# A change to a kernel

A Trainium2 kernel in raw Bass. Each change is traced through the code before it is run; then its result is given, and at the end why.

## The inputs

From the reference program:

~~~python
D_MODEL = 1024
BATCH = 1
SEQ = 512
DEPTH = 1
CHUNK = 64
N_META = 16
D_CONV = D_MODEL // 4
CONV_WIDTH = 31
N_Q_HEADS = 8
N_KV_HEADS = 2
HEAD_DIM = 64
D_ATTN = N_Q_HEADS * HEAD_DIM
D_KV = N_KV_HEADS * HEAD_DIM
WINDOW = 128
N_PREV_CHUNKS = WINDOW // CHUNK - 1
N_HGRN_HEADS = 4
HGRN_DIM = 64
D_HGRN = N_HGRN_HEADS * HGRN_DIM
D_MIX = D_CONV + D_ATTN + D_HGRN
IN_SPLITS = (2 * D_CONV, D_ATTN, D_KV, D_KV, D_HGRN, D_HGRN, D_HGRN, D_HGRN)
D_IN_PROJ = 2 * D_CONV + D_ATTN + 2 * D_KV + 4 * D_HGRN
N_GROUPS = 4
EXPERTS_PER_GROUP = 8
N_EXPERTS = N_GROUPS * EXPERTS_PER_GROUP
TOP_K = 2
D_EXPERT = D_MODEL // 4
EPS = 1e-6
kernel_name = "hymba_chunked_conv_swa_hgrn2_hmoe"
_drawn_inputs = setup_inputs
def setup_inputs(seed: int = 0) -> dict:
    key = jax.random.key(seed)
    ks = jax.random.split(key, 24)
    def n(k, shape, scale):
        return scale * jax.random.normal(k, shape, jnp.float32)
    return {
        "x": n(ks[0], (BATCH, SEQ, D_MODEL), 1.0),
        "meta_tokens": n(ks[1], (N_META, D_MODEL), 1.0),
        "mix_norm": 1.0 + n(ks[2], (DEPTH, D_MODEL), 0.02),
        "w_in": n(ks[3], (DEPTH, D_MODEL, D_IN_PROJ), D_MODEL ** -0.5),
        "conv_dw_w": n(ks[4], (DEPTH, CONV_WIDTH, D_CONV), CONV_WIDTH ** -0.5),
        "conv_dw_b": n(ks[5], (DEPTH, D_CONV), 0.02),
        "conv_ln_g": 1.0 + n(ks[6], (DEPTH, D_CONV), 0.02),
        "conv_ln_b": n(ks[7], (DEPTH, D_CONV), 0.02),
        "attn_sinks": n(ks[8], (DEPTH, N_Q_HEADS), 0.5),
        "hgrn_lb_logits": n(ks[9], (DEPTH, D_HGRN), 0.5),
        "hgrn_norm_g": 1.0 + n(ks[10], (DEPTH, D_HGRN), 0.02),
        "w_out": n(ks[11], (DEPTH, D_MIX, D_MODEL), D_MIX ** -0.5),
        "ffn_norm": 1.0 + n(ks[12], (DEPTH, D_MODEL), 0.02),
        "w_router_group": n(ks[13], (DEPTH, D_MODEL, N_GROUPS), D_MODEL ** -0.5),
        "b_router_group": n(ks[14], (DEPTH, N_GROUPS), 0.01),
        "w_router_expert": n(ks[15], (DEPTH, D_MODEL, N_EXPERTS), D_MODEL ** -0.5),
        "b_router_expert": n(ks[16], (DEPTH, N_EXPERTS), 0.01),
        "w_exp_gate": n(ks[17], (DEPTH, N_EXPERTS, D_MODEL, D_EXPERT), D_MODEL ** -0.5),
        "w_exp_up": n(ks[18], (DEPTH, N_EXPERTS, D_MODEL, D_EXPERT), D_MODEL ** -0.5),
        "w_exp_down": n(ks[19], (DEPTH, N_EXPERTS, D_EXPERT, D_MODEL), D_EXPERT ** -0.5),
        "final_norm": 1.0 + n(ks[20], (D_MODEL,), 0.02),
    }
def setup_inputs(seed=0):
    import zlib
    import numpy as np
    out = dict(_drawn_inputs(seed))
    spreads = {}
    factors = {'conv_ln_g': 9.369,
     'conv_ln_b': 3.949,
     'attn_sinks': 15.319,
     'hgrn_norm_g': 11.845,
     'b_router_group': 11.442,
     'b_router_expert': 12.745,
     'final_norm': 8.67,
     'ffn_norm': 2.673}
    for name, (base, spread) in spreads.items():
        noise = np.random.default_rng([zlib.crc32(name.encode()), seed]).standard_normal(out[name].shape)
        drawn = base * np.exp(spread * noise) if base else spread * noise
        out[name] = __import__('jax').numpy.asarray(drawn.astype(out[name].dtype))
    for name, factor in factors.items():
        out[name] = (out[name] * factor).astype(out[name].dtype)
    return out
~~~

## The kernel

This version passes the check below. Parts that the changes do not touch are left out, as marked.

~~~python
import numpy as np
import concourse.bass as bass
from concourse import mybir
from collections import namedtuple
from contextlib import ExitStack
F32 = mybir.dt.float32
I32 = mybir.dt.int32
U32 = mybir.dt.uint32
ALU = mybir.AluOpType
ACT = mybir.ActivationFunctionType
AX = mybir.AxisListType.X
P = 128
D = 1024
KT = D // P
SEQ = 512
NT = SEQ // P
META = 16
# ... lines 18 to 42 left out
def rows_plan():
    first = [("early", c, [(2 * c + n, ROWS_A * n, ROWS_A) for n in range(2)]) for c in range(EARLY)]
    rest = [("late" if c else "picked", AT_REST + c, [(p, ROWS_B * n, ROWS_B) for n, p in enumerate(ps)]) for c, ps in enumerate(REST)]
    heavy = [("late", p - RING, [(p, 0, 64), (p, 64, 64)]) for p in range(RING, AT_MID)]
    mixed = [("late", HEAVY + m, [(p, 0, 64), (AT_LIGHT + m, 64, 32)] + ([(AT_LIGHT2 + m, 96, 32)] if AT_LIGHT2 + m < NE else []))
             for m, p in enumerate([SLOTS, *range(AT_MID, AT_LIGHT)])]
    plan = [first[0], rest[0], first[1], rest[1], first[2]]
    for i, m in enumerate(mixed):
# ... lines 51 to 62 left out
for _i, (_, _, _blocks) in enumerate(PLAN):
    for _n, (_p, _row, _size) in enumerate(_blocks):
        BLOCKS.append(Block(USE.index(_p), _i, _size, _row, _n == 0, _n + 1 == len(_blocks)))
LAST_OF = [max(n for n, k in enumerate(BLOCKS) if k.s == s) for s in range(NE)]
END_OF = [max(n for n, k in enumerate(BLOCKS) if k.i == i) for i in range(len(PLAN))]
AHEAD = END_OF[1] + 1
KIND = [k for k, _, _ in PLAN]
GATHERED = [i for i, k in enumerate(KIND) if k != "picked"]
PICKED = KIND.index("picked")
def buffer_of(i):
    return GATHERED.index(i) % XS
# ... lines 74 to 77 left out
C_A, C_GATE, C_Q, C_K, C_V = 0, 256, 512, 1024, 1152
C_HQ, C_HF, C_HI, C_HG = 1280, 1536, 1792, 2048
D_IN = 2304
K_ID = 0
K_ONE = K_ID + P
K_EPS = K_ONE + P
K_FIRST = K_EPS + 1
K_TRI = K_FIRST
# ... lines 86 to 97 left out
def shape_constants():
# ... lines 99 to 107 left out
    for n, h in enumerate(LEVELS):
# ... lines 109 to 127 left out
def trunk(nc, x, meta_tokens, mix_norm, w_in, conv_dw_w, conv_dw_b, conv_ln_g, conv_ln_b, attn_sinks,
          hgrn_norm_g, w_out, ffn_norm, w_router_group, b_router_group, w_router_expert,
          b_router_expert, w_exp_gate, w_exp_up, w_exp_down, final_norm, table, normed, expert_out, resid, out):
    ctx = ExitStack()
    with ctx:
# ... lines 133 to 136 left out
        bank = [ctx.enter_context(nc.psum_tensor(f"bank{i}", [P, 512], F32)) for i in range(8)]
        area_w = sb("area_w", [P, KT * D_IN])
        area_x = sb("area_x", [P, NT * D])
        cst = sb("cst", [P, K_ALL])
        cols = sb("cols", [P, 78])
# ... lines 142 to 155 left out
        w_in_sb = area_w[:, :].rearrange("p (k n) -> p k n", k=KT)
        w_out_sb = area_w[:, 0:KT * D].rearrange("p (k n) -> p k n", k=KT)
        xs = area_x[:, :].rearrange("p (j d) -> p j d", j=NT)
        hT = area_h[:, :].rearrange("p (k t) -> p k t", k=KT)
        mixT = area_m[:, :].rearrange("p (k t) -> p k t", k=KT)
        TT = META + SEQ
# ... lines 162 to 181 left out
        meta_x = zt_flat[0:META, 0:D]
# ... lines 183 to 187 left out
        hgrn_cols = [w_in_sb[:, k, C_HQ:C_HQ + 1024] for k in range(3, 7)]
        k2 = hgrn_cols[0].rearrange("p (c i e) -> p c i e", c=NC_, i=2)
        k2m = w_in_sb[:, 7, D_IN - 128:].rearrange("p (i e) -> p i e", i=2)
# ... lines 191 to 210 left out
        ident = cst[:, K_ID:K_ID + P]
        eps = cst[:, K_EPS:K_EPS + 1]
        one = cst[:, K_ONE:K_ONE + 1]
        ss, rstd = stat[:, 0:5], stat[:, 5:10]
        d_cst, d_rest, d_par, d_meta, d_sink = sem("d_cst"), sem("d_rest"), sem("d_par"), sem("d_meta"), sem("d_sink")
        d_x = [sem(f"d_x{j}") for j in range(NT)]
        d_win = [sem(f"d_win{i}") for i in range(8)]
        d_wout = [sem("d_wout0"), sem("d_wout1")]
        d_resid = sem("d_resid")
        rstd_ready = sem("rstd_ready"); xn_ready = sem("xn_ready")
        par_T = sem("par_T"); cols_ready = sem("cols_ready")
        xT_done = sem("xT_done"); metaT = sem("metaT"); hT_v = sem("hT_v"); hT_a = sem("hT_a")
        product = sem("product"); evac = sem("evac"); glu_done = sem("glu_done")
# ... lines 224 to 262 left out
        idx_es, idx_eg = (cut(cols, EARLY).bitcast(I32) for _ in range(2))
        early_row, placed = (cut(cols, 2 * ET).rearrange("p (k j) -> p k j", k=2) for _ in range(2))
        beyond_early = cut(cols, SLOTS)
# ... lines 266 to 277 left out
        both = cut(cst, NT * NE).rearrange("p (j n) -> p j n", j=NT)
# ... lines 279 to 302 left out
        wr_ready = sem("wr_ready"); counts = sem("counts"); order_in = sem("order_in"); ordered = sem("ordered")
        tables = sem("tables"); picks = sem("picks"); ranks = sem("ranks"); match = sem("match"); slots = sem("slots"); routed = sem("routed"); rest_in = sem("rest_in")
        d_gu = [sem(f"d_gu{i}") for i in range(RING)]; d_dn = [sem(f"d_dn{i}") for i in range(RING)]; d_spill = sem("d_spill")
        d_xg = [sem(f"d_xg{i}") for i in range(XS)]; d_sc = [sem(f"d_sc{i}") for i in range(2)]
        xT_made = sem("xT_made"); xT_lo = sem("xT_lo"); xT_hi = sem("xT_hi")
        gu_done = sem("gu_done"); sg_ready = sem("sg_ready"); act_ready = sem("act_ready")
        aT_made = sem("aT_made"); aT_ready = sem("aT_ready"); dn_done = sem("dn_done"); y_lo = sem("y_lo"); y_hi = sem("y_hi")
        nstep = sem("nstep"); first_sum = sem("first_sum")
        m_free = sem("m_free"); m_w = sem("m_w"); m_col = sem("m_col"); m_xg = sem("m_xg")
        m_xT = sem("m_xT"); m_xTa = sem("m_xTa"); m_xTv = sem("m_xTv"); m_gu = sem("m_gu"); m_sg = sem("m_sg"); m_act = sem("m_act")
        m_aT = sem("m_aT"); m_aTr = sem("m_aTr"); m_down = sem("m_down"); m_ylo = sem("m_ylo"); m_yhi = sem("m_yhi"); m_sc = sem("m_sc")
        summed = sem("summed"); ostat = sem("ostat"); o_ready = sem("o_ready"); d_out = sem("d_out")
        passed = sem("passed")
        PROD = (["gate0", "gate1", "a0", "a1", "hq0", "hq1", "hg0", "hg1", "hf0", "hf1", "k",
                 "v0", "v1", "v2", "v3", "vm"])
        WITH_META = ["gate0", "gate1", "a0", "a1", "hf0", "hf1", "k"]
        COL = {"gate0": C_GATE, "gate1": C_GATE + P, "a0": C_A, "a1": C_A + P, "hq0": C_HQ, "hq1": C_HQ + P,
               "hg0": C_HG, "hg1": C_HG + P, "hf0": C_HF, "hf1": C_HF + P, "k": C_K}
        LOADS = [(C_GATE, 256), (C_A, 256), (C_HQ, 256), (C_HG, 256), (C_HF, 256), (C_K, 256), (C_HI, 256), (C_Q, 512)]
        LOAD_OF = {"gate": 0, "a": 1, "hq": 2, "hg": 3, "hf": 4, "k": 5, "v": 6}
        EVAC = [n for n in PROD if n not in ("a0", "a1")]
        def made(n):
            return PROD.index(n) + 1
        def taken(n):
            return EVAC.index(n) + 1
        HALF = TT // 2
        ONE_BANK = {"hq0": 6, "hq1": 7, "hg0": 6, "hg1": 7, "v0": 2, "v1": 3, "v2": 0, "v3": 1, "vm": 2}
        def banks_of(n):
            if n in WITH_META:
                first_bank = 2 * (WITH_META.index(n) % 3)
                return [first_bank, first_bank + 1]
            return [ONE_BANK[n]]
        def pbank(n):
# ... lines 336 to 341 stand in the diff
            sp.dma_start(w_gate_up[slot][:, 1], of(w_exp_up).rearrange("(p k) n -> p k n", k=KT)).then_inc(d, 16)
        def load_gate_up(sp, of, slot, d):
            load_gate(sp, of, slot, d)
            load_up(sp, of, slot, d)
        def load_down(sp, of, slot, d):
            sp.dma_start(w_down[slot], of(w_exp_down).rearrange("(f p) n -> p f n", f=2)).then_inc(d, 16)
        def mixer_sync(sp):
# ... lines 349 to 358 stand in the diff
                sp.dma_start(w_out_sb[:, :, i * 512:(i + 1) * 512], wo_v[:, :, i * 512:(i + 1) * 512]).then_inc(d_wout[i], 16)
            sp.wait_ge(g_done, 14)
            sp.dma_start(xs, x[0].rearrange("(j p) d -> p j d", p=P)).then_inc(d_resid, 16)
            def of(s_):
                return lambda w: w[0, s_]
            sp.wait_ge(y_h, 2)
            load_gate_up(sp, of(0), 0, d_gu[0])
            load_gate_up(sp, of(2), 2, d_gu[2])
            load_down(sp, of(2), 2, d_dn[2])
            load_gate(sp, of(3), 3, d_gu[3])
            load_down(sp, of(3), 3, d_dn[3])
            sp.wait_ge(y_a, 2 * NT)
            load_gate_up(sp, of(1), 1, d_gu[1])
            load_down(sp, of(1), 1, d_dn[1])
            load_up(sp, of(3), 3, d_gu[3])
            sp.wait_ge(wr_ready, 1)
            load_gate_up(sp, of(4), 4, d_gu[4])
            load_down(sp, of(4), 4, d_dn[4])
            sp.wait_ge(oproj, 2 * NT)
            load_down(sp, of(0), 0, d_dn[0])
            load_gate_up(sp, of(5), 5, d_gu[5])
            load_down(sp, of(5), 5, d_dn[5])
            sp.wait_ge(h2_done, 2 * NT)
            sp.dma_start(resid.rearrange("(j p) d -> p j d", p=P), xs).then_inc(d_spill, 16)
            sp.wait_ge(d_spill, 16)
            sp.wait_ge(xf_ready, NT)
            load_gate_up(sp, of(6), 6, d_gu[6])
        def mixer_scalar(act):
            an = [0]
            def step(ins):
                an[0] += 1
                ins.then_inc(a_step, 1)
                act.wait_ge(a_step, an[0])
            act.dma_start(cst[:, 0:K_FIRST], table[:, 0:K_FIRST]).then_inc(d_cst, 16)
            act.dma_start(rows[0:62, :], conv_dw_w[0].rearrange("t (c p) -> (t c) p", p=P)).then_inc(d_par, 16)
            act.dma_start(rows[62:70, :], mix_norm[0].rearrange("(c p) -> c p", p=P)).then_inc(d_par, 16)
            for i, a in enumerate((conv_dw_b, conv_ln_g, conv_ln_b, hgrn_norm_g)):
                act.dma_start(rows[70 + 2 * i:72 + 2 * i, :], a[0].rearrange("(c p) -> c p", p=P)).then_inc(d_par, 16)
            act.dma_start(rows[78:86, :], ffn_norm[0].rearrange("(c p) -> c p", p=P)).then_inc(d_par, 16)
# ... lines 398 to 416 stand in the diff
                i = int(n[1:]) if n[1:].isdigit() else int(n[-1]) if n[-1].isdigit() else 0
                if n.startswith("gate"):
                    nc.scalar.activation(sig[:, i, 0:HALF], half_of(n, 0), ACT.Sigmoid).then_inc(a_step, 1); an[0] += 1
                    nc.scalar.activation(sig[:, i, HALF:], half_of(n, 1), ACT.Sigmoid).then_inc(evac, 1)
                elif n.startswith("hq"):
                    nc.scalar.activation(qf[:, i, :], src[:, :], ACT.Silu).then_inc(evac, 1)
                elif n.startswith("hg"):
                    nc.scalar.activation(mixT[:, 6 + i, :], src[:, :], ACT.Silu).then_inc(evac, 1)
                elif n.startswith("hf"):
                    nc.scalar.activation(zt[:, i, 0:HALF], half_of(n, 0), ACT.Identity).then_inc(a_step, 1); an[0] += 1
                    nc.scalar.activation(zt[:, i, HALF:], half_of(n, 1), ACT.Identity).then_inc(evac, 1)
                    if i == 1:
                        act.wait_ge(evac, taken(n))
                        act.wait_ge(a_step, an[0])
                        act.preload_act_table_set("natural_log_exp_and_others")
                        step(nc.scalar.activation(lf, zt, ACT.Abs))
                        step(nc.scalar.activation(lf, lf, ACT.Exp, scale=-1.0))
                        nc.scalar.activation(b, lf, ACT.Ln, bias=one).then_inc(softplus, 1)
                        act.wait_ge(gates, 2)
                        nc.scalar.activation(kf, kf, ACT.Exp, scale=-1.0).then_inc(kf_ready, 1)
                elif n == "k":
                    for g in range(2):
                        for half in range(2):
                            dst, s = slice(half * HD, half * HD + HD), slice(g * HD, g * HD + HD)
                            nc.scalar.activation(kT[dst, g, 0:HALF], half_of(n, 0)[s, :], ACT.Copy).then_inc(a_step, 1); an[0] += 1
                            last = nc.scalar.activation(kT[dst, g, HALF:], half_of(n, 1)[s, :], ACT.Copy)
                            if g == half == 1:
                                last.then_inc(evac, 1)
                            else:
                                last.then_inc(a_step, 1); an[0] += 1
                elif n == "vm":
                    act.wait_ge(pads, 1)
                    for j in range(1, NT):
                        nc.scalar.activation(vp[HD:HD + META, j, :], src[0:META, 0:P], ACT.Copy).then_inc(a_step, 1); an[0] += 1
                    nc.scalar.activation(vm[0:META, :], src[0:META, 0:P], ACT.Copy).then_inc(a_step, 1); an[0] += 1
                    for ti in range(2):
                        s = src[32 * ti + 32:32 * ti + 32 + META, :]
                        nc.scalar.activation(v2m[0:META, ti, :], s[:, 0:HD], ACT.Copy).then_inc(a_step, 1); an[0] += 1
                        last = nc.scalar.activation(v2m[HD:HD + META, ti, :], s[:, HD:P], ACT.Copy)
# ... lines 456 to 459 left out
                elif n.startswith("v"):
                    nc.scalar.activation(va[:, i, :], src[:, 0:P], ACT.Copy).then_inc(a_step, 1); an[0] += 1
                    if i + 1 < NT:
                        nc.scalar.activation(vp[0:HD, i + 1, :], src[HD:P, 0:P], ACT.Copy).then_inc(a_step, 1); an[0] += 1
                    s = src[:, P:P + 256].rearrange("p (i h e) -> p i h e", i=2, h=2)
                    for cp in range(2):
                        for hp in range(2):
                            last = nc.scalar.activation(v2[hp * HD:hp * HD + HD, 2 * i + cp, :, :],
                                                        s[cp * HD:cp * HD + HD, :, hp, :], ACT.Copy)
# ... lines 469 to 483 left out
            for ti in range(2):
                src = bank[5 + ti][:, :].rearrange("p (r h e) -> p r h e", r=4, h=2)
                for hp in range(2):
                    nc.scalar.activation(k2[hp * HD:hp * HD + HD, 0::2, ti, :], src[0:HD, :, hp, :], ACT.Copy).then_inc(k2_a, 1)
            def queries_out(i):
                act.wait_ge(q_made, i + 1)
                nc.scalar.activation(qT[:, i, :], bank[QUERY_BANK[i]][:, :], ACT.Copy, scale=HD ** -0.5).then_inc(q_out, 1)
# ... lines 491 to 496 left out
            nc.scalar.activation(ed[0][:, 0, :], ed[0][:, 0, :], ACT.Exp, scale=-0.5).then_inc(crstd, 1)
            act.wait_ge(cnorm, 2)
            for i in range(2):
                nc.scalar.activation(mixT[:, i, :], mixT[:, i, :], ACT.Silu, scale=cols[:, 72 + i:73 + i],
                                     bias=cols[:, 74 + i:75 + i]).then_inc(y_c, 1)
# ... lines 502 to 505 left out
            def head_factor(ti):
                act.wait_ge(ms_done, ti + 1)
                step(nc.scalar.activation(o_factor[:, ti, :], bank[7][:, :], ACT.Ln, bias=eps))
                nc.scalar.activation(o_factor[:, ti, :], o_factor[:, ti, :], ACT.Exp, scale=-0.5).then_inc(orstd, 1)
# ... lines 510 to 517 left out
            def tile_a(u):
# ... lines 519 to 522 left out
                nc.scalar.activation(pa[0:lo, :], bank[5][0:lo, :], ACT.Copy).then_inc(pa_ready, 1)
            def heads_out(u):
# ... lines 525 to 529 left out
                nc.scalar.activation(mixT[:, 2 + 2 * g:4 + 2 * g, p * P:(p + 1) * P], src, ACT.Copy).then_inc(y_a, 1)
            def second_norm(j):
                act.wait_ge(h2_done, 2 * j + 2)
                step(nc.scalar.activation(xf[:, j, :], xs[:, j, :], ACT.Square, accum_out=ss[:, j:j + 1]))
                step(nc.scalar.activation(rstd[:, j:j + 1], ss[:, j:j + 1], ACT.Ln, bias=eps, scale=1.0 / D))
                nc.scalar.activation(rstd[:, j:j + 1], rstd[:, j:j + 1], ACT.Exp, scale=-0.5).then_inc(fstat, 1)
            def router_half(j):
                act.wait_ge(xfT, 2 * j + 2)
                src = bank[TURN_BANK[j, 1]][:, :].rearrange("p (k t) -> p k t", k=4)
                nc.scalar.activation(mixT[:, 4:8, j * P:(j + 1) * P], src, ACT.Copy).then_inc(hfT_a, 1)
# ... lines 540 to 550 left out
                if u > 0:
                    tile_a(u)
                if u == 1:
                    head_squares(1)
                if u == U - 1:
                    router_half(1)
                heads_out(u)
                if u < 2:
                    head_factor(u)
                if u == U - 2:
                    router_half(0)
                if u >= 4 and u % 2 == 0:
                    second_norm(u // 2 - 2)
            router_half(2)
            second_norm(2)
            second_norm(3)
            def weights():
                act.wait_ge(gdiff, 1)
                nc.scalar.activation(gexp, gexp, ACT.Exp).then_inc(gprob, 1)
                act.wait_ge(ediff, 1)
                nc.scalar.activation(wd, wd, ACT.Exp).then_inc(eprob, 1)
                act.preload_act_table_set("silu_and_others")
            return weights
        def mixer_vector(dve):
            vn = [0]
            def step(ins):
                vn[0] += 1
                ins.then_inc(v_step, 1)
                dve.wait_ge(v_step, vn[0])
            def mark(ins):
                vn[0] += 1
                ins.then_inc(v_step, 1)
                return vn[0]
# ... lines 584 to 606 stand in the diff
                dve.wait_ge(product, made(n))
                mark(V.tensor_tensor(glu[:, i, TAPS - 1:TAPS - 1 + HALF], half_of(n, 0), sig[:, i, 0:HALF], ALU.mult))
                V.tensor_tensor(glu[:, i, TAPS - 1 + HALF:], half_of(n, 1), sig[:, i, HALF:], ALU.mult).then_inc(glu_done, 1)
            dve.wait_ge(glu_done, 2)
            dve.wait_ge(v_step, vn[0])
            last = [0, 0]
            for t in range(TAPS):
                for i in range(2):
                    src = glu[:, i, META + t:META + t + SEQ]
                    w = cols[:, 2 * t + i:2 * t + i + 1]
                    if t == 0:
                        last[i] = mark(V.tensor_scalar(mixT[:, i, :], src, w, cols[:, 70 + i:71 + i], ALU.mult, ALU.add))
                    else:
                        dve.wait_ge(v_step, last[i])
                        ins = V.scalar_tensor_tensor(out=mixT[:, i, :], in0=src, scalar=w, in1=mixT[:, i, :],
                                                     op0=ALU.mult, op1=ALU.add)
                        if t == TAPS - 1:
                            ins.then_inc(conv_done, 1)
                        else:
                            last[i] = mark(ins)
            dve.wait_ge(d_rest, 16)
            dve.wait_ge(softplus, 1)
            V.scalar_tensor_tensor(out=lf, in0=zt, scalar=0.0, in1=b, op0=ALU.min, op1=ALU.subtract).then_inc(gates, 1)
            V.scalar_tensor_tensor(out=kf, in0=zt, scalar=0.0, in1=b, op0=ALU.max, op1=ALU.add).then_inc(gates, 1)
            dve.wait_ge(gates, 2)
            for i in range(2):
                mark(V.tensor_tensor_scan(b[:, i, 0:META], cst[:, K_ONE:K_ONE + META], lf[:, i, 0:META], 0.0, ALU.mult, ALU.add))
                ins = V.tensor_tensor_scan(b[:, i, META:], cst[:, K_RESET:K_RESET + SEQ], lf[:, i, META:], 0.0, ALU.mult, ALU.add)
                if i == 0:
                    mark(ins)
                else:
                    ins.then_inc(b_ready, 1)
            dve.wait_ge(b_ready, 1)
            dve.wait_ge(v_step, vn[0])
            bc = b[:, :, META:].rearrange("p i (c t) -> p i c t", t=CHUNK)
            mark(V.tensor_tensor(dm, b[:, :, META - 1:META].to_broadcast([P, 2, META]), b[:, :, 0:META], ALU.subtract))
            V.tensor_tensor(ed[0].rearrange("p i (c t) -> p i c t", t=CHUNK),
                            bc[:, :, :, CHUNK - 1:CHUNK].to_broadcast([P, 2, NC_, CHUNK]), bc, ALU.subtract).then_inc(lev_d, 1)
            def level_decay(l):
# ... lines 646 to 648 left out
                mid = bl[:, :, :, h - 1:h].to_broadcast([P, 2, SEQ // (2 * h), h])
# ... lines 650 to 721 left out
            def normal(u):
# ... lines 723 to 727 left out
                V.tensor_tensor(sc[i][:, :, lo:], sc[i][:, :, lo:], rs[i].unsqueeze(2).to_broadcast([P, 4, DW - lo]), ALU.mult)\
# ... lines 729 to 737 left out
            def hgrn_out(ti):
                dve.wait_ge(orstd, ti + 1)
                step(V.tensor_tensor(o_sb[:, ti, :], o_sb[:, ti, :], o_factor[:, ti, :], ALU.mult))
                V.scalar_tensor_tensor(out=mixT[:, 6 + ti, :], in0=o_sb[:, ti, :], scalar=cols[:, 76 + ti:77 + ti],
# ... lines 742 to 745 left out
            for n in range(2 * (nl + 1)):
                ti, l = n % 2, (nl - n // 2)
                dve.wait_ge(g_done, n + 1)
                m = cst[:, K_MASK + l * CHUNK:K_MASK + (l + 1) * CHUNK].unsqueeze(1).to_broadcast([P, NC_, CHUNK])
# ... lines 750 to 763 left out
            def residual(i):
# ... lines 765 to 768 left out
                h = xs[:, j, n * 512:(n + 1) * 512]
                V.tensor_tensor(h, h, bank[7][:, :], ALU.add).then_inc(h2_done, 1)
            def normed_rows(j):
# ... lines 772 to 775 left out
                V.scalar_tensor_tensor(out=xf[:, j, :], in0=xs[:, j, :], scalar=rstd[:, j:j + 1], in1=gain,
# ... lines 777 to 789 left out
            def select(js, logits_in, n_logits):
                dve.wait_ge(logits, n_logits)
                for j in js:
                    dve.wait_ge(fstat, j + 1)
                    after(j, V.scalar_tensor_tensor(out=logit[:, j, :], in0=logits_in[:, j * NR:(j + 1) * NR], scalar=rstd[:, j:j + 1],
# ... lines 795 to 808 left out
                for j in js:
                    ready(j)
                    after(j, V.scalar_tensor_tensor(out=groups_of(ev[:, j, :]),
                                                    in0=oh4[:, j, :].unsqueeze(2).to_broadcast([P, NG, EPG]), scalar=NEG,
# ... lines 813 to 838 left out
            def build_codes():
# ... lines 840 to 842 left out
                for c, ps in enumerate(REST):
                    for n, e in enumerate(ps):
# ... lines 845 to 848 left out
            def early_rows():
                dve.wait_ge(ranks, 1)
                step(V.tensor_tensor(early_of, picked[:, :, 0:ET, 0:SLOTS],
                                     rank_early[:, :, 0:SLOTS].unsqueeze(1).to_broadcast([P, 2, ET, SLOTS]), ALU.mult))
                step(V.tensor_reduce(early_row, early_of, AX, ALU.add))
                by_row = [P, 2 * ET, ROWS_A]
                V.tensor_tensor(early_slot, cst[:, K_IOTA:K_IOTA + ROWS_A].unsqueeze(1).to_broadcast(by_row),
                                early_row.rearrange("p k j -> p (k j)").unsqueeze(2).to_broadcast(by_row), ALU.is_equal).then_inc(match, 1)
# ... lines 857 to 860 left out
            def early_known():
                mark(V.tensor_tensor(rank[:, 0:ET, :], rank_early, code.unsqueeze(1).to_broadcast([P, ET, NE]), ALU.add))
# ... lines 863 to 870 left out
            for u in range(U):
# ... lines 872 to 885 left out
                if u == 3:
                    dve.wait_ge(d_rt, 64)
                    V.tensor_tensor(wr, wr, ffn_gain.unsqueeze(2).to_broadcast([P, KT, NR]), ALU.mult).then_inc(wr_ready, 1)
# ... lines 889 to 904 left out
            mark(V.tensor_tensor(early_val, picked[:, :, 0:ET, 0:SLOTS],
                                 tok2[:, :, 0:ET].unsqueeze(3).to_broadcast([P, 2, ET, SLOTS]), ALU.mult))
# ... lines 907 to 918 left out
            V.tensor_tensor(gexp, logit[:, :, 0:NG], gm.unsqueeze(2).to_broadcast([P, NT, NG]), ALU.subtract).then_inc(gdiff, 1)
# ... lines 920 to 926 left out
            def sort_in():
# ... lines 928 to 943 left out
                V.tensor_tensor(rest_is.rearrange("p (e r) -> p e r", e=len(REST[0])),
                                cst[:, K_IOTA + 1:K_IOTA + 1 + ROWS_B].unsqueeze(1).to_broadcast(by_rest),
                                rest_rank.unsqueeze(2).to_broadcast(by_rest), ALU.is_equal).then_inc(rest_in, 1)
# ... lines 947 to 964 left out
            def words():
# ... lines 966 to 971 left out
                mark(V.tensor_tensor(rank, rank, packed.unsqueeze(1).to_broadcast([P, NT, NE]), ALU.add))
# ... lines 973 to 975 left out
                step(V.tensor_tensor(rank, rank, packed.unsqueeze(1).to_broadcast([P, NT, NE]), ALU.add))
                two = [P, 2, NT, NE]
                step(V.tensor_tensor(of_pick, picked, rank.unsqueeze(1).to_broadcast(two), ALU.mult))
                step(V.tensor_reduce(w_f, of_pick, AX, ALU.add))
                step(V.tensor_copy(word, w_f))
            def places():
# ... lines 982 to 991 left out
                mark(V.scalar_tensor_tensor(out=row_x, in0=over_blk, scalar=-float(BC), in1=over_by, op0=ALU.mult, op1=ALU.add))
                step(V.scalar_tensor_tensor(out=col_x, in0=over_blk, scalar=float(COLUMNS), in1=fq, op0=ALU.add, op1=ALU.add))
                mark(V.copy_predicated(col_f, beyond, col_x))
                step(V.copy_predicated(row_f, beyond, row_x))
                by_block = [P, 2 * NT, NCOL]
                blocks = block_is.rearrange("p k j b -> p (k j) b")
                step(V.tensor_tensor(blocks, cst[:, K_IOTA:K_IOTA + NCOL].unsqueeze(1).to_broadcast(by_block),
                                     col_f.rearrange("p k j -> p (k j)").unsqueeze(2).to_broadcast(by_block), ALU.is_equal))
                mark(V.tensor_tensor(blocks, blocks,
                                     tok2.rearrange("p k j -> p (k j)").unsqueeze(2).to_broadcast(by_block), ALU.mult))
                for k in range(2):
                    for j in range(0, NT, 2):
                        V.tensor_tensor(slot_is[:, k, j:j + 2, :], cst[:, K_IOTA:K_IOTA + P].unsqueeze(1).to_broadcast([P, 2, P]),
                                        row_f[:, k, j:j + 2].unsqueeze(2).to_broadcast([P, 2, P]), ALU.is_equal).then_inc(match, 1)
            def index():
                dve.wait_ge(slots, 2)
                step(V.tensor_scalar(idx_s, bank[7][:, 0:NCOL], float(FAR), None, ALU.add))
                V.tensor_scalar(idx_g, idx_s, FAR + SEQ - 1, None, ALU.bitwise_and).then_inc(routed, 1)
            def spare_in():
                step(V.tensor_tensor(diag[0:NE, :], incl[0:NE, :], ident[0:NE, 0:NE], ALU.mult))
                step(V.tensor_reduce(incl_col[0:NE, :], diag[0:NE, :], AX, ALU.add))
                V.tensor_scalar(upto[0:NE, :], cst[0:NE, K_IOTA:K_IOTA + NE], incl_col[0:NE, :], None, ALU.is_ge).then_inc(order_in, 1)
            def spares():
                dve.wait_ge(ordered, 3)
                mark(V.tensor_scalar(tab[0:1, 1:1 + MORE], bank[7][0:1, NE:2 * NE], float(NE - 1), None, ALU.min))
                step(V.tensor_copy(tab[0:1, 0:1], incl[0:1, NE - 1:NE]))
                dve.wait_ge(gprob, 1)
                step(V.tensor_reduce(gsum, gexp, AX, ALU.add))
                dve.wait_ge(eprob, 1)
                step(V.tensor_scalar(w1, wd, 1.0, None, ALU.add))
                step(V.tensor_tensor(w1, w1, gsum, ALU.mult))
                step(V.reciprocal(w1, w1))
                V.tensor_tensor(w2, w1, wd, ALU.mult).then_inc(tables, 1)
            return sort_in, order, experts, words, places, index, spare_in, spares
# ... lines 1026 to 1047 stand in the diff
                    for o in [o for o in before if i in banks_of(o)][-1:]:
                        if o[0] == "a":
                            pe.wait_ge(glu_done, int(o[1]) + 1)
                        else:
                            pe.wait_ge(evac, taken(o))
            def product_of(n):
                freed(n)
                out_b = pbank(n)
                if n == "vm":
                    pe.wait_ge(d_win[5], 16)
                    pe.wait_ge(d_win[6], 16)
                    for k in range(KT):
                        for q, c0 in enumerate((C_V, C_HI, C_HI + P)):
                            ins = T.matmul(out_b[32 * q:32 * q + META, 0:P], hT[:, k, 0:META], w_in_sb[:, k, c0:c0 + P],
                                           start=(k == 0), stop=(k == KT - 1), tile_position=(0, 32 * q))
                elif n[0] == "v":
                    pe.wait_ge(d_win[5], 16)
                    pe.wait_ge(d_win[6], 16)
                    t0 = META + P * int(n[1])
                    for c0, n0, w in ((C_V, 0, P), (C_HI, P, 256)):
                        for k in range(KT):
                            ins = T.matmul(out_b[:, n0:n0 + w], hT[:, k, t0:t0 + P], w_in_sb[:, k, c0:c0 + w],
                                           start=(k == 0), stop=(k == KT - 1))
                else:
                    pe.wait_ge(d_win[LOAD_OF[n.rstrip("0123")]], 16)
                    for k in range(KT):
                        w = w_in_sb[:, k, COL[n]:COL[n] + P]
                        if n in WITH_META:
                            for h in range(2):
                                ins = T.matmul(half_of(n, h), w, hT[:, k, h * HALF:(h + 1) * HALF], start=(k == 0), stop=(k == KT - 1))
                        else:
# ... lines 1079 to 1085 stand in the diff
                    pe.wait_ge(d_rest, 16)
                    pe.wait_ge(evac, taken("hg1"))
                    for i in range(2):
                        ins = T.matmul(bank[7][:, :], mean, mixT[:, i, :], start=(i == 0), stop=(i == 1))
                    ins.then_inc(mean_done, 1)
            pe.wait_ge(kb_ready, 1)
            pe.wait_ge(cen_done, 2)
            for ti in range(2):
                for r in range(4):
                    T.transpose(bank[5 + ti][:, r * P:(r + 1) * P], kb[:, ti, META + r * P:META + (r + 1) * P], ident)
                ins = T.transpose(bank[7][0:META, ti * P:(ti + 1) * P], kb[:, ti, 0:META], ident)
                ins.then_inc(kbT, 1)
            rest = [(i, k) for i in range(4) for k in range(KT)]
            def some_queries(count):
                for i, k in rest[:count]:
                    if k == 0 and i == 0:
                        pe.wait_ge(d_win[7], 16)
                    if i == 3 and k == 0:
                        pe.wait_ge(q_out, 2)
                    ins = T.matmul(bank[QUERY_BANK[i]][:, :], w_in_sb[:, k, C_Q + i * P:C_Q + (i + 1) * P], hT[:, k, META:],
                                   start=(k == 0), stop=(k == KT - 1))
                    if k == KT - 1:
                        ins.then_inc(q_made, 1)
                del rest[:count]
            pe.wait_ge(evac, taken("k"))
            some_queries(KT)
            pe.wait_ge(evac, len(EVAC))
            pe.wait_ge(k2_a, 4)
            pe.wait_ge(k2_v, 6)
            for c in range(NC_):
                o = bank[c // 4][:, (c % 4) * P:(c % 4) * P + P].rearrange("p (i e) -> p i e", i=2)
                for ti in range(2):
                    for hp in range(2):
                        s = slice(hp * HD, hp * HD + HD)
# ... lines 1120 to 1184 left out
            def turn(u):
# ... lines 1186 to 1191 left out
                for h in range(4):
                    T.transpose(bank[5][0:HD + META - lo, h * P:(h + 1) * P], sc[i][:, h, lo:HD + META], ident)
                    ins = T.transpose(bank[6][:, h * P:(h + 1) * P], sc[i][:, h, HD + META:], ident)
# ... lines 1195 to 1228 left out
            def router_turn(j, n):
                pe.wait_ge(h2_done, 2 * j + n + 1)
                for k in range(4):
                    ins = T.transpose(bank[TURN_BANK[j, n]][:, k * P:(k + 1) * P], xs[:, j, (4 * n + k) * P:(4 * n + k + 1) * P], ident)
# ... lines 1233 to 1299 left out
        def mixer_gpsimd(pool):
            Q = nc.gpsimd
            pool.wait_ge(product, 1)
            Q.dma_start(rbias[:, 0:NG], b_router_group[0:1, :].to_broadcast([P, NG])).then_inc(d_rt, 16)
            Q.dma_start(rbias[:, NG:], b_router_expert[0:1, :].to_broadcast([P, NE])).then_inc(d_rt, 16)
            Q.dma_start(gain, ffn_norm[0:1, :].to_broadcast([P, D])).then_inc(d_gain, 16)
# ... lines 1306 to 1312 left out
        def turn_x(T, src):
            cols_of = src.rearrange("p (d k) -> p k d", k=KT)
            for k in range(KT):
                ins = T.transpose(bank[2 + k // 4][:, (k % 4) * P:(k % 4 + 1) * P], cols_of[:, k, :], ident)
# ... lines 1317 to 1330 left out
        def turn_act(T):
            return T.transpose(bank[4][:, 0:P], ab, ident)
        def turn_act_small(T):
            return T.transpose(bank[4][:, 0:BC], ab[BC:P, :], ident[BC:P, BC:P])
# ... lines 1335 to 1361 left out
        def rows_back(queue, k):
            for j in range(NT):
                queue.dma_start(ye[k][:, j, :], expert_out[k * SEQ + j * P:k * SEQ + (j + 1) * P, :]).then_inc(d_x[j], 16)
        def experts_sync(sp):
# ... lines 1366 to 1378 left out
            sp.dma_start(xs, resid.rearrange("(j p) d -> p j d", p=P)).then_inc(d_resid, 16)
# ... lines 1380 to 1394 left out
            for j in range(NT):
                sp.wait_ge(o_ready, j + 1)
                n = D if j < NT - 1 else D // 2
                sp.dma_start(out[0, j * P:(j + 1) * P, 0:n], xs[:, j, 0:n]).then_inc(d_out, 16)
            sp.wait_ge(d_out, 16 * (NT + 1))
        def experts_scalar(act, weights):
            A_ = nc.scalar
            def x_half(i):
                act.wait_ge(xT_made, i + 1)
                A_.activation(xT_half(i, 0), bank_half(0)[:, :, 0:rows_of(i)], ACT.Copy).then_inc(xT_lo, 1)
            def x_halves(i):
                x_half(i)
                A_.activation(xT_half(i, 1), bank_half(1)[:, :, 0:rows_of(i)], ACT.Copy).then_inc(xT_hi, 1)
            def act_turned(b_):
                act.wait_ge(aT_made, b_ + 1)
                n = 2 * BLOCKS[b_].size
                A_.activation(aT[:, 0:n], bank[4][:, 0:n], ACT.Copy).then_inc(aT_ready, 1)
            def y_both(b_):
# ... lines 1413 to 1416 left out
                if k.size == BC:
                    A_.activation(y_part(yb[k.i % 2], k.row, 0), src[0:BC, :], ACT.Copy).then_inc(y_lo, 1)
                    A_.activation(y_part(yb[k.i % 2], k.row, 1), src[BC:P, :], ACT.Copy).then_inc(y_hi, 1)
                else:
                    for q in range(4):
                        ins = A_.activation(y_quarter(yb[k.i % 2], k.row, q), src[q * 32:(q + 1) * 32, 0:256], ACT.Copy)
# ... lines 1423 to 1432 left out
            def y_out(b_):
# ... lines 1434 to 1438 left out
                if k.size == BC:
                    A_.activation(y_part(yb[k.i % 2], k.row, 0), src[0:BC, :], ACT.Copy).then_inc(y_lo, 1)
                else:
                    A_.activation(y_quarter(yb[k.i % 2], k.row, 0), src[0:32, 0:256], ACT.Copy)
                    A_.activation(y_quarter(yb[k.i % 2], k.row, 1), src[32:64, 0:256], ACT.Copy).then_inc(y_lo, 1)
# ... lines 1444 to 1457 left out
            with act.If(more > 0):
                with act.Fori(0, more) as m:
                    act.wait_ge(m_xT, m + 1)
                    A_.activation(xT_half(0, 0), bank_half(0), ACT.Copy).then_inc(m_xTa, 1)
# ... lines 1462 to 1464 left out
                    A_.activation(y_part(yb[0], 0, 0), bank[5][0:BC, :], ACT.Copy).then_inc(m_ylo, 1)
# ... lines 1466 to 1471 left out
            for j in range(NT):
                act.wait_ge(summed, j + 1)
                A_.activation(area_w[:, JUNK:JUNK + D], xs[:, j, :], ACT.Square, accum_out=ss[:, j:j + 1]).then_inc(nstep, 1)
                act.wait_ge(nstep, 2 * j + 1)
                A_.activation(rstd[:, j:j + 1], ss[:, j:j + 1], ACT.Ln, bias=eps, scale=1.0 / D).then_inc(nstep, 1)
                act.wait_ge(nstep, 2 * j + 2)
                A_.activation(rstd[:, j:j + 1], rstd[:, j:j + 1], ACT.Exp, scale=-0.5).then_inc(ostat, 1)
            act.wait_ge(o_ready, NT + 1)
            act.dma_start(out[0, ET * P:, D // 2:], xs[:, ET, D // 2:]).then_inc(d_out, 16)
        def experts_vector(dve, sort_in, order, experts, words, places, index, spare_in, spares):
# ... lines 1482 to 1517 left out
            index()
# ... lines 1519 to 1540 left out
            def row_sum(j):
                dve.wait_ge(d_resid, 32)
                dve.wait_ge(d_x[j], 16 + 32)
                V.scalar_tensor_tensor(out=xs[:, j, :], in0=ye[0][:, j, :], scalar=w1[:, j:j + 1], in1=xs[:, j, :],
                                       op0=ALU.mult, op1=ALU.add).then_inc(first_sum, 1)
                dve.wait_ge(first_sum, j + 1)
                V.scalar_tensor_tensor(out=xs[:, j, :], in0=ye[1][:, j, :], scalar=w2[:, j:j + 1], in1=xs[:, j, :],
                                       op0=ALU.mult, op1=ALU.add).then_inc(summed, 1)
            def row_norm(j):
# ... lines 1550 to 1552 left out
                for c in [slice(0, D)] if j < NT - 1 else [slice(0, D // 2), slice(D // 2, D)]:
                    V.scalar_tensor_tensor(out=xs[:, j, c], in0=xs[:, j, c], scalar=rstd[:, j:j + 1], in1=gain_out[:, c],
# ... lines 1555 to 1672 left out
        def experts_gpsimd(pool):
# ... lines 1674 to 1677 left out
            def rows_in(i):
                n = ET * P if KIND[i] == "early" else SEQ
                c = GATHERED.index(i) - XS
# ... lines 1681 to 1704 left out
            Q.dma_start(gain_out, final_norm.rearrange("(a d) -> a d", a=1).to_broadcast([P, D])).then_inc(d_gain, 16)
# ... lines 1706 to 1776 left out
~~~

## The check

Each version is built for the chip and then run in the instruction-level simulator with its race detector on. The run must end, and the outputs must be finite and agree with the reference within bounds. A version can fail by a data race, a semaphore race, a deadlock, NaN or inf, wrong values, a read of memory that it has not written, or a refusal by the build. The simulator fills memory that was never written with NaN and refuses most reads of bytes that still belong to an earlier tile.

## Change 1, to the kernel above

~~~diff
--- before.py
+++ after.py
@@ -336,6 +336,15 @@
             return bank[banks_of(n)[0]]
         def half_of(n, h):
             return bank[banks_of(n)[h]][:, 0:HALF]
+        NORMS = [0, 1, NT, 2, 3]
+        def turned(j, k):
+            c = k % 2 * 2 * P + j % 2 * P
+            return bank[(2, 3, 4, 5)[k // 2] if j < 2 else (6, 7, 4, 5)[k // 2]][:, c:c + P]
+        def turned_pair(h, k):
+            c = k % 2 * 2 * P
+            return bank[((2, 3, 4, 5), (6, 7, 4, 5))[h][k // 2]][:, c:c + 2 * P]
+        def hT_pair(h, k):
+            return hT[:, k, META + 2 * P * h:META + 2 * P * (h + 1)]
         def load_gate(sp, of, slot, d):
             sp.dma_start(w_gate_up[slot][:, 0], of(w_exp_gate).rearrange("(p k) n -> p k n", k=KT)).then_inc(d, 16)
         def load_up(sp, of, slot, d):
@@ -349,10 +358,11 @@
             sp.dma_start(meta_x[:, :], meta_tokens).then_inc(d_meta, 16)
             for j in range(NT):
                 sp.dma_start(xs[:, j, :], x[0, j * P:(j + 1) * P, :]).then_inc(d_x[j], 16)
-            sp.dma_start(cst[:, K_FIRST:], table[:, K_FIRST:]).then_inc(d_rest, 16)
             w_v = w_in[0].rearrange("(k p) n -> p k n", p=P)
             for i, (c0, n) in enumerate(LOADS):
                 sp.dma_start(w_in_sb[:, :, c0:c0 + n], w_v[:, :, c0:c0 + n]).then_inc(d_win[i], 16)
+                if i == 1:
+                    sp.dma_start(cst[:, K_FIRST:], table[:, K_FIRST:]).then_inc(d_rest, 16)
             sp.wait_ge(q_made, 4)
             wo_v = w_out[0].rearrange("(k p) n -> p k n", p=P)
             for i in range(2):
@@ -398,19 +408,26 @@
             act.dma_start(sink[:, :], attn_sinks.to_broadcast([P, NQ])).then_inc(d_sink, 16)
             act.wait_ge(d_cst, 16)
             act.preload_act_table_set("natural_log_exp_and_others")
-            for j in [4, 0, 1, 2, 3]:
-                rws = META if j == 4 else P
-                src = meta_x[:, :] if j == 4 else xs[:, j, :]
-                act.wait_ge(d_meta if j == 4 else d_x[j], 16)
+            def first_norm(j):
+                rws = META if j == NT else P
+                src = meta_x[:, :] if j == NT else xs[:, j, :]
+                act.wait_ge(d_meta if j == NT else d_x[j], 16)
                 junk = area_g[0:rws, 2 * (TAPS - 1 + TT):2 * (TAPS - 1 + TT) + D]
                 step(nc.scalar.activation(junk, src, ACT.Square, accum_out=ss[0:rws, j:j + 1]))
                 step(nc.scalar.activation(rstd[0:rws, j:j + 1], ss[0:rws, j:j + 1], ACT.Ln, bias=eps[0:rws], scale=1.0 / D))
                 nc.scalar.activation(rstd[0:rws, j:j + 1], rstd[0:rws, j:j + 1], ACT.Exp, scale=-0.5).then_inc(rstd_ready, 1)
-            act.wait_ge(rstd_ready, 5)
-            act.wait_ge(xT_done, NT)
+                act.wait_ge(rstd_ready, NORMS.index(j) + 1)
+            def turned_out(h):
+                act.wait_ge(xT_done, 2 * h + 2)
+                for k in (2, 3, 6, 7):
+                    nc.scalar.activation(hT_pair(h, k), turned_pair(h, k), ACT.Copy, scale=cols[:, 62 + k:63 + k]).then_inc(hT_a, 1)
+            for j in NORMS[0:3]:
+                first_norm(j)
             act.wait_ge(cols_ready, 1)
-            for k in range(1, KT, 2):
-                nc.scalar.activation(hT[:, k, META:], bank[k][:, :], ACT.Copy, scale=cols[:, 62 + k:63 + k]).then_inc(hT_a, 1)
+            turned_out(0)
+            for j in NORMS[3:]:
+                first_norm(j)
+            turned_out(1)
             for n in EVAC:
                 act.wait_ge(product, made(n))
                 src = pbank(n)
@@ -584,23 +601,28 @@
             V = nc.vector
             mark(V.memset(glu[:, :, 0:TAPS - 1], 0.0))
             V.memset(vp[:, :, :], 0.0).then_inc(pads, 1)
+            def normed_x(j):
+                dve.wait_ge(rstd_ready, NORMS.index(j) + 1)
+                src, rws = (meta_x[:, :], META) if j == NT else (xs[:, j, :], P)
+                V.tensor_scalar(src, src, rstd[0:rws, j:j + 1], None, ALU.mult).then_inc(xn_ready, 1)
+            def turned_out(h):
+                dve.wait_ge(xT_done, 2 * h + 2)
+                for k in (0, 1, 4, 5):
+                    V.tensor_scalar(hT_pair(h, k), turned_pair(h, k), cols[:, 62 + k:63 + k], None, ALU.mult).then_inc(hT_v, 1)
+            normed_x(0)
+            normed_x(1)
             dve.wait_ge(par_T, 1)
             mark(V.tensor_copy(ffn_gain, bank[6][:, 78:86]))
             V.tensor_copy(cols[:, :], bank[6][:, 0:78]).then_inc(cols_ready, 1)
+            normed_x(NT)
             dve.wait_ge(cols_ready, 1)
-            for n, j in enumerate([4, 0, 1, 2, 3]):
-                dve.wait_ge(rstd_ready, n + 1)
-                if j == 4:
-                    V.tensor_scalar(meta_x[:, :], meta_x[:, :], rstd[0:META, 4:5], None, ALU.mult).then_inc(xn_ready, 1)
-                else:
-                    V.tensor_scalar(xs[:, j, :], xs[:, j, :], rstd[:, j:j + 1], None, ALU.mult).then_inc(xn_ready, 1)
-                if j == 0:
-                    dve.wait_ge(metaT, 1)
-                    V.tensor_tensor(hT[:, :, 0:META], bank[7][:, 0:P].rearrange("p (k t) -> p k t", k=KT),
-                                    cols[:, 62:70].unsqueeze(2).to_broadcast([P, KT, META]), ALU.mult).then_inc(hT_v, 1)
-            dve.wait_ge(xT_done, NT)
-            for k in range(0, KT, 2):
-                V.tensor_scalar(hT[:, k, META:], bank[k][:, :], cols[:, 62 + k:63 + k], None, ALU.mult).then_inc(hT_v, 1)
+            turned_out(0)
+            dve.wait_ge(metaT, 1)
+            V.tensor_tensor(hT[:, :, 0:META], bank[7][:, 0:P].rearrange("p (k t) -> p k t", k=KT),
+                            cols[:, 62:70].unsqueeze(2).to_broadcast([P, KT, META]), ALU.mult).then_inc(hT_v, 1)
+            normed_x(2)
+            normed_x(3)
+            turned_out(1)
             dve.wait_ge(evac, taken("gate1"))
             for i in range(2):
                 n = f"a{i}"
@@ -1026,22 +1048,35 @@
         def mixer_tensor(pe):
             T = nc.tensor
             pe.wait_ge(d_cst, 16)
+            def turn_tile(j):
+                pe.wait_ge(xn_ready, NORMS.index(j) + 1)
+                for k in range(KT):
+                    ins = T.transpose(turned(j, k), xs[:, j, k * P:(k + 1) * P], ident)
+                ins.then_inc(xT_done, 1)
+            def half_product(n, h):
+                for k in range(KT):
+                    ins = T.matmul(half_of(n, h), w_in_sb[:, k, COL[n]:COL[n] + P], hT[:, k, h * HALF:(h + 1) * HALF],
+                                   start=(k == 0), stop=(k == KT - 1))
+                return ins
+            turn_tile(0)
             pe.wait_ge(d_par, 112)
             T.transpose(bank[6][:, 0:86], rows[:, :], ident[0:86, 0:86]).then_inc(par_T, 1)
-            pe.wait_ge(xn_ready, 1)
+            turn_tile(1)
+            pe.wait_ge(xn_ready, NORMS.index(NT) + 1)
             for k in range(KT):
                 ins = T.transpose(bank[7][:, k * META:(k + 1) * META], meta_x[:, k * P:(k + 1) * P], ident[0:META, 0:META])
             ins.then_inc(metaT, 1)
-            for j in range(NT):
-                pe.wait_ge(xn_ready, j + 2)
-                if j == 0:
-                    pe.wait_ge(cols_ready, 1)
-                    pe.wait_ge(hT_v, 1)
-                for k in range(KT):
-                    ins = T.transpose(bank[k][:, j * P:(j + 1) * P], xs[:, j, k * P:(k + 1) * P], ident)
-                ins.then_inc(xT_done, 1)
+            pe.wait_ge(d_win[0], 16)
             pe.wait_ge(hT_v, 5)
             pe.wait_ge(hT_a, 4)
+            half_product("gate0", 0)
+            turn_tile(2)
+            turn_tile(3)
+            half_product("gate1", 0)
+            pe.wait_ge(hT_v, 9)
+            pe.wait_ge(hT_a, 8)
+            half_product("gate0", 1).then_inc(product, 1)
+            half_product("gate1", 1).then_inc(product, 1)
             def freed(n):
                 before = PROD[:PROD.index(n)]
                 for i in banks_of(n):
@@ -1079,7 +1114,7 @@
                             ins = T.matmul(out_b[:, :], w, hT[:, k, META:], start=(k == 0), stop=(k == KT - 1))
                 ins.then_inc(product, 1)
             mean = cst[:, K_MEAN:K_MEAN + P]
-            for n in PROD:
+            for n in PROD[2:]:
                 product_of(n)
                 if n == "v0":
                     pe.wait_ge(conv_done, 2)
~~~

### Trace

1. The hunks in order.
- Hunk 1 adds `NORMS = [0, 1, 4, 2, 3]`, `turned`, `turned_pair`, `hT_pair`; banks 2 to 7.
- Hunk 2 moves the `d_rest` load of `cst[:, K_FIRST:]` after `LOADS[1]`.
- Hunk 3 (ScalarE) reorders the norms and evacuates in two halves; `hT_a` goes from 4 to 8 increments.
- Hunk 4 (VectorE) reorders `normed_x`, the `cols` copy, the meta multiply; `hT_v` goes from 5 to 9.
- Hunk 5 (TensorE) adds `turn_tile`, `half_product`; gate0 and gate1 halves are issued by hand.
- Hunk 6 starts the loop at `PROD[2:]`.

2. Shapes. TT = 528, HALF = 264. `c = k % 2 * 2 * P + j % 2 * P` reads as (k%2)·256 + (j%2)·128. j=0, k=0: bank 2, 0:128. j=1, k=0: bank 2, 128:256. j=0, k=1: bank 2, 256:384. j=1, k=7: bank 5, 384:512. j=2, k=0: bank 6, 0:128. j=3, k=3: bank 7, 384:512. j=2, k=4: bank 4, 0:128. `turned_pair(h, k)` covers c:c+256, both tiles of the pair, and `hT_pair` is 256 wide: 16:272 and 272:528. Layout matches, all within 512 columns.

3. Bank split between readers. h=0: VectorE k = 0, 1, 4, 5 reads banks 2 and 4; ScalarE k = 2, 3, 6, 7 reads banks 3 and 5. h=1: VectorE banks 6 and 4, ScalarE banks 7 and 5. The Trainium skill, page "PSUM — Partial Sum Buffer", states that two engines on one bank and quadrant collide, reads included; within one half the sets are disjoint. Across halves: ScalarE reads bank 7 after `xT_done >= 4`, which follows TensorE's `pe.wait_ge(hT_v, 5)`, and the fifth `hT_v` increment is VectorE's meta read of bank 7. Closed.

4. Semaphore counts. `rstd_ready` rises in order j = 0, 1, 4, 2, 3 to 1..5; `normed_x` waits `NORMS.index(j) + 1` = 1, 2, 3, 4, 5 in the same order. `xn_ready` likewise; `turn_tile` waits 1, 2, then meta 3, then 4, 5. `xT_done`: 1, 2 after tiles 0, 1; 3, 4 after tiles 2, 3; `turned_out` waits 2 and 4. `hT_v`: 4 from `turned_out(0)`, 5 from meta, 9 at the end. `hT_a`: 4 then 8. Each semaphore has one incrementing engine, and ScalarE and VectorE queues are FIFO by that page. `product`: 1, 2 for gate0, gate1 equal `made`. Waits on `hT_v` or `hT_a` in left-out lines cannot be checked.

5. Deadlock? ScalarE norms 0, 1, 4 need DMAs only. VectorE norms 0, 1, then `par_T`, which TensorE gives after `turn_tile(0)` (`xn_ready` 1). `cols_ready`, `normed_x(4)`, `xT_done` 2, `metaT` after `xn_ready` 3. TensorE waits `hT_v` 5 and `hT_a` 4, both reachable without tiles 2, 3. ScalarE norms 2, 3, VectorE `normed_x(2)`, `normed_x(3)`, tiles 2, 3, then 9 and 8. No cycle.

6. Overwrites by `turn_tile(2)`, `turn_tile(3)`. Bank 6 held the parameter transpose, read by the `ffn_gain` and `cols` copies; these precede `turned_out(0)` on VectorE, which waits `cols_ready` 1, and `hT_v` 5 follows. The `ffn_gain` copy comes before the `cols` copy in the FIFO queue. Bank 7 freed at `hT_v` 5; bank 4 read by VectorE (`hT_v` 4), bank 5 by ScalarE (`hT_a` 4). All under `pe.wait_ge(hT_v, 5)` and `pe.wait_ge(hT_a, 4)`.

7. `turn_tile(1)` and the meta transposes against the readers: VectorE reads bank 6 while TensorE writes banks 2 to 5 and 7; the removed `cols_ready` and `hT_v` 1 waits guarded banks 6, 7, which tiles 0, 1 no longer touch. VectorE and ScalarE read banks 2 to 5 while TensorE writes only bank 7 (meta). Different banks.

8. Gate halves. `banks_of("gate0")` = [0, 1], `banks_of("gate1")` = [2, 3]. `half_product("gate0", 0)` writes bank 0, reads `hT[:, k, 0:264]`, inside meta 0:16 plus pair 0 up to 272, written by `hT_v` 5 and `hT_a` 4. Weights: `COL` 256 and 384, both within `LOADS[0]` = (256, 256), covered by `pe.wait_ge(d_win[0], 16)`. `half_product("gate1", 0)` writes bank 2, last read by VectorE in `turned_out(0)`, done at `hT_v` 4; meanwhile `turned_out(1)` reads banks 4 to 7 and writes `hT` 272:528, disjoint from 0:264. Half 1 reads 264:528 after 9 and 8; bank 3 was ScalarE's, free at `hT_a` 4. Each group opens with `start=(k == 0)` in its own bank. The increment of `product` 2 on gate1 half 1 covers gate1 half 0, since the Trainium skill, page "TensorE: Matmul & The Clock Gate", states that matmuls finish in program order.

9. Following products. `a0` takes banks 4, 5: `freed` finds no earlier product there, but the readers in `turned_out(1)` finished by `hT_v` 9 and `hT_a` 8. `hq0`, `hq1` on banks 6, 7 likewise. `a1` on banks 0, 1 waits `evac` for gate0, as `before` still uses the whole `PROD`.

10. Same-engine neighbours. ScalarE: `junk` is rewritten each norm; `step` waits after Square and Ln, and the new `act.wait_ge(rstd_ready, ...)` follows each Exp. `ss` and `rstd` columns differ per j. `cols` as scale is behind `act.wait_ge(cols_ready, 1)`. VectorE: `normed_x(NT)` reads no `cols`; `turned_out(0)` comes after `dve.wait_ge(cols_ready, 1)`. The `mark` count is unchanged. Operands: PSUM source, SBUF fp32 output, 256 columns, legal on both engines; Copy with a pointer scale keeps its form. In-place writes of `xs[:, 2]`, `xs[:, 3]` follow ScalarE's reads through `rstd_ready` 4, 5. `meta_x` lies in `zt_flat`, whose placement is left out; its last reader, the meta transpose, still precedes every product.

11. `d_rest`. `eps`, `one`, `ident` lie below K_FIRST under `d_cst`. The scans wait `dve.wait_ge(d_rest, 16)`, the mean `pe.wait_ge(d_rest, 16)`. One DMA, one count of 16; only its issue time moves.

12. Weighing. No fault was found in counts, banks or layout. The riskiest new accesses are tiles 2 and 3 overwriting banks 4 to 7 and gate1 half 0 writing bank 2 mid-evacuation; `pe.wait_ge(hT_v, 5)` and `pe.wait_ge(hT_a, 4)` close them. Remaining risk lies in left-out aliasing. The forecast is a pass.

Verdict before the run: it passes the check (chance of passing: 85 in 100).

### Result

The version passed the check. It also gave the right result on a Trainium2 chip.

## Why change 1 passed

A near version failed with a data race:

~~~text
PsumBankConflict: PSUM bank conflict (core 0): Activation READ(bank2) and the earlier DVE READ(bank2) both use PSUM bank 2, partitions 0-31, and nothing orders them: the earlier instruction is DVE instruction #8 and engine Activation is only synchronized with DVE instructions through #6.
[cut]
~~~

From that version to this one:

~~~diff
--- before.py
+++ after.py
@@ -420,5 +420,5 @@
             def turned_out(h):
                 act.wait_ge(xT_done, 2 * h + 2)
-                for k in range(1, KT, 2):
+                for k in (2, 3, 6, 7):
                     nc.scalar.activation(hT_pair(h, k), turned_pair(h, k), ACT.Copy, scale=cols[:, 62 + k:63 + k]).then_inc(hT_a, 1)
             for j in NORMS[0:3]:
@@ -608,5 +608,5 @@
             def turned_out(h):
                 dve.wait_ge(xT_done, 2 * h + 2)
-                for k in range(0, KT, 2):
+                for k in (0, 1, 4, 5):
                     V.tensor_scalar(hT_pair(h, k), turned_pair(h, k), cols[:, 62 + k:63 + k], None, ALU.mult).then_inc(hT_v, 1)
             normed_x(0)
~~~

The change packs two k values into each PSUM bank: `turned_pair(h, k)` picks its bank by `k // 2`, so k = 0 and k = 1 both lie in bank 2 for h = 0. VectorE and ScalarE start `turned_out(h)` on the same `xT_done` count, and no wait orders one against the other. Only the choice of k keeps them apart. `for k in (0, 1, 4, 5)` gives VectorE banks 2, 4, then 6, 4; `for k in (2, 3, 6, 7)` gives ScalarE banks 3, 5, then 7, 5.

The rule comes from the Trainium skill, page "PSUM — Partial Sum Buffer": two engines on one bank and quadrant at once collide, read against read and on disjoint columns too, and colliding readers mostly get wrong data. The message applies the same rule.

The near version kept `range(1, KT, 2)` and `range(0, KT, 2)`. There ScalarE's k = 1 (columns 256:512) and VectorE's k = 0 (columns 0:256) both read bank 2, the pair in "Activation READ(bank2) and the earlier DVE READ(bank2)". Counted from 1, VectorE's instruction #8 is the k = 0 multiply of `turned_out(0)`, and #6 is the `cols` copy that raises `cols_ready`, the only VectorE increment ScalarE has waited on by then. In the original kernel the same even and odd split was safe because `bank[k]` gave each k its own bank.

The trace in hindsight. The forecast was right. Step 3 decided it: it mapped each engine's k values to banks, found the sets disjoint in both halves, and closed ScalarE's later read of bank 7 through `pe.wait_ge(hT_v, 5)`. Steps 6 and 8 closed the overwrites. Step 12 ranked the overwrites of banks 4 to 7 as the riskiest access, while the near version broke at the split of step 3. Step 4 left open any `hT_v` or `hT_a` waits in left-out lines, and step 10 rested on the unprinted placement of `zt_flat`, in which `meta_x` lies; the check raised nothing on either, and the chip run gave the right result.

To carry over. When a change repacks PSUM so that several slices share a bank, and ScalarE and VectorE evacuate concurrently behind the same wait, map each engine's loop indices to bank numbers again and confirm the two sets are disjoint, unless the two engines read different quadrants; disjoint columns are not enough.
